# Reordering the start of the expert loop: the scaled-residual matmuls are split by token tile and interleaved with the first experts, with matching ScalarE order

A Trainium2 kernel in raw Bass, reviewed for correctness before it was run.

## The reference

~~~python
import math
import jax, jax.numpy as jnp
from jax import lax
import numpy as np
D_MODEL = 1024
BATCH = 1
SEQ = 256
DEPTH = 2
DN_ALPHA = (2 * DEPTH) ** 0.25
DN_BETA = (8 * DEPTH) ** -0.25
LN_EPS = 1e-5
CONV_WIDTH = D_MODEL // 2
CONV_GROUPS = 8
CONV_TAPS = 3
LRU_WIDTH = D_MODEL // 2
LRU_HEADS = 8
LRU_HEAD_DIM = LRU_WIDTH // LRU_HEADS
LRU_CONV_TAPS = 4
LRU_C = 8.0
L0_IN_COLS = 3 * CONV_WIDTH + 2 * LRU_WIDTH
N_HEADS = 16
HEAD_DIM = 64
N_KV_GROUPS = 4
HEADS_PER_GROUP = N_HEADS // N_KV_GROUPS
KV_WIDTH = N_KV_GROUPS * HEAD_DIM
CMP_STRIDE = 16
CMP_BLOCK = 2 * CMP_STRIDE
CMP_HIDDEN = 256
SEL_BLOCK = 64
N_SEL = 16
WINDOW = 512
Q_BLOCK = 128
ROPE_THETA = 10000.0
L1_IN_COLS = N_HEADS * HEAD_DIM + 6 * KV_WIDTH + 3 * N_HEADS
FORCE = 1e4
NEG = -1e30
TINY = 1e-30
N_GROUPS = 4
EXPERTS_PER_GROUP = 8
N_EXPERTS = N_GROUPS * EXPERTS_PER_GROUP
TOP_K = 2
EXPERT_FF = 512
MOE_BLOCK = 256
kernel_name = "hybrid_conv_rglru_nsa_hiermoe_deepnorm"
F32 = jnp.float32
def _layernorm(x, g, b):
    xf = x.astype(F32)
    mu = jnp.mean(xf, -1, keepdims=True)
    var = jnp.mean(jnp.square(xf - mu), -1, keepdims=True)
    y = (xf - mu) * lax.rsqrt(var + LN_EPS)
    return (y * g.astype(F32) + b.astype(F32)).astype(x.dtype)
def _causal_dwconv(x, w):
    taps, S = w.shape[0], x.shape[1]
    xp = jnp.pad(x, ((0, 0), (taps - 1, 0), (0, 0)))
    y = xp[:, 0:S] * w[0]
    for k in range(1, taps):
        y = y + xp[:, k:k + S] * w[k]
    return y
def _rglru(xc, w_a, b_a, w_x, b_x, lam):
    Bn, S, C = xc.shape
    xh = xc.reshape(Bn, S, LRU_HEADS, LRU_HEAD_DIM)
    r = jax.nn.sigmoid((jnp.einsum('bshi,hij->bshj', xh, w_a).reshape(Bn, S, C) + b_a).astype(F32))
    i = jax.nn.sigmoid((jnp.einsum('bshi,hij->bshj', xh, w_x).reshape(Bn, S, C) + b_x).astype(F32))
    log_a = -LRU_C * r * jax.nn.softplus(-lam.astype(F32))
    a = jnp.exp(log_a)
    mult = jnp.sqrt(jnp.maximum(-jnp.expm1(2.0 * log_a), 0.0))
    u = mult * i * xc.astype(F32)
    def comb(left, right):
        a1, b1 = left
        a2, b2 = right
        return a1 * a2, a2 * b1 + b2
    _, h = lax.associative_scan(comb, (a, u), axis=1)
    return h.astype(xc.dtype)
def _even_mixer(x, w_in, conv_w, lru_conv_w, lru_conv_b, w_a, b_a, w_x, b_x, lam, w_out):
    z = x @ w_in
    W = CONV_WIDTH
    bg, cg, hc, gate, xl = jnp.split(z, [W, 2 * W, 3 * W, 3 * W + LRU_WIDTH], axis=-1)
    y_conv = bg * _causal_dwconv(cg * hc, conv_w)
    xc = _causal_dwconv(xl, lru_conv_w) + lru_conv_b
    y_lru = _rglru(xc, w_a, b_a, w_x, b_x, lam) * jax.nn.gelu(gate)
    return jnp.concatenate([y_conv, y_lru], axis=-1) @ w_out
def _rope(x, cos, sin):
    xf = x.astype(F32)
    x1, x2 = jnp.split(xf, 2, axis=-1)
    c = cos[None, :, None, :]
    s = sin[None, :, None, :]
    return jnp.concatenate([x1 * c - x2 * s, x2 * c + x1 * s], axis=-1).astype(x.dtype)
def _masked_softmax(s, mask):
    s = jnp.where(mask, s, NEG)
    s = s - jnp.max(s, axis=-1, keepdims=True)
    p = jnp.exp(s) * mask
    return p / jnp.maximum(jnp.sum(p, axis=-1, keepdims=True), TINY)
def _compress(k, pe, w1, w2):
    Bn, S, G, dk = k.shape
    ch = k.reshape(Bn, S // CMP_STRIDE, CMP_STRIDE, G, dk)
    blocks = jnp.concatenate([ch[:, :-1], ch[:, 1:]], axis=2)
    blocks = blocks + pe[None, None, :, None, :]
    flat = blocks.transpose(0, 1, 3, 2, 4).reshape(Bn, blocks.shape[1], G, CMP_BLOCK * dk)
    return jax.nn.gelu(flat @ w1) @ w2
def _nsa_mixer(x, w_in, cmp_k_pe, cmp_k_w1, cmp_k_w2, cmp_v_pe, cmp_v_w1, cmp_v_w2, w_out):
    Bn, S, _ = x.shape
    G, R, dk = N_KV_GROUPS, HEADS_PER_GROUP, HEAD_DIM
    z = x @ w_in
    qd = N_HEADS * HEAD_DIM
    cuts = [qd + j * KV_WIDTH for j in range(7)]
    q, kc, vc, ks, vs, kw, vw, gl = jnp.split(z, cuts, axis=-1)
    q = q.reshape(Bn, S, N_HEADS, dk)
    kc, vc, ks, vs, kw, vw = [t.reshape(Bn, S, G, dk) for t in (kc, vc, ks, vs, kw, vw)]
    pos = jnp.arange(S, dtype=F32)
    inv = ROPE_THETA ** (-jnp.arange(0, dk, 2, dtype=F32) / dk)
    ang = pos[:, None] * inv[None, :]
    cos, sin = jnp.cos(ang), jnp.sin(ang)
    q = _rope(q, cos, sin)
    kc = _rope(kc, cos, sin)
    ks = _rope(ks, cos, sin)
    kw = _rope(kw, cos, sin)
    gates = jax.nn.sigmoid(gl.astype(F32)).reshape(Bn, S, G, R, 3)
    kcmp = _compress(kc, cmp_k_pe, cmp_k_w1, cmp_k_w2)
    vcmp = _compress(vc, cmp_v_pe, cmp_v_w1, cmp_v_w2)
    n_cmp = kcmp.shape[1]
    n_slc = S // SEL_BLOCK
    n_top = min(N_SEL, n_slc)
    ksb = ks.reshape(Bn, n_slc, SEL_BLOCK, G, dk).transpose(0, 3, 1, 2, 4)
    vsb = vs.reshape(Bn, n_slc, SEL_BLOCK, G, dk).transpose(0, 3, 1, 2, 4)
    kwp = jnp.pad(kw, ((0, 0), (WINDOW, 0), (0, 0), (0, 0)))
    vwp = jnp.pad(vw, ((0, 0), (WINDOW, 0), (0, 0), (0, 0)))
    c_start = jnp.arange(n_cmp) * CMP_STRIDE
    j_idx = jnp.arange(n_slc)
    j_start = j_idx * SEL_BLOCK
    overlap = ((c_start[:, None] < j_start[None, :] + SEL_BLOCK)
               & (c_start[:, None] + CMP_BLOCK > j_start[None, :])).astype(F32)
    scale = HEAD_DIM ** -0.5
    bidx = jnp.arange(Bn)[:, None, None, None]
    gidx = jnp.arange(G)[None, :, None, None]
    def block(qi):
        qs = qi * Q_BLOCK
        t = qs + jnp.arange(Q_BLOCK)
        qb = lax.dynamic_slice_in_dim(q, qs, Q_BLOCK, 1).reshape(Bn, Q_BLOCK, G, R, dk)
        gb = lax.dynamic_slice_in_dim(gates, qs, Q_BLOCK, 1)
        s_c = jnp.einsum('bqgrd,bcgd->bgrqc', qb, kcmp).astype(F32) * scale
        m_c = (c_start + CMP_BLOCK - 1)[None, :] <= t[:, None]
        p_c = _masked_softmax(s_c, m_c)
        o_c = jnp.einsum('bgrqc,bcgd->bqgrd', p_c.astype(x.dtype), vcmp)
        imp = jnp.einsum('bgrqc,cj->bgqj', p_c, overlap)
        bt = t // SEL_BLOCK
        forced = ((j_idx[None, :] == 0) | (j_idx[None, :] == bt[:, None])
                  | (j_idx[None, :] == bt[:, None] - 1))
        future = j_idx[None, :] > bt[:, None]
        imp = jnp.where(forced, FORCE, jnp.where(future, -FORCE, imp))
        _, sel = lax.top_k(imp, n_top)
        ksel = ksb[bidx, gidx, sel]
        vsel = vsb[bidx, gidx, sel]
        s_s = jnp.einsum('bqgrd,bgqnkd->bgrqnk', qb, ksel).astype(F32) * scale
        kpos = sel[..., None] * SEL_BLOCK + jnp.arange(SEL_BLOCK)
        m_s = (kpos <= t[None, None, :, None, None]).reshape(Bn, G, 1, Q_BLOCK, n_top * SEL_BLOCK)
        p_s = _masked_softmax(s_s.reshape(Bn, G, R, Q_BLOCK, n_top * SEL_BLOCK), m_s)
        p_s = p_s.reshape(Bn, G, R, Q_BLOCK, n_top, SEL_BLOCK).astype(x.dtype)
        o_s = jnp.einsum('bgrqnk,bgqnkd->bqgrd', p_s, vsel)
        kwb = lax.dynamic_slice_in_dim(kwp, qs, WINDOW + Q_BLOCK, 1)
        vwb = lax.dynamic_slice_in_dim(vwp, qs, WINDOW + Q_BLOCK, 1)
        wpos = qs - WINDOW + jnp.arange(WINDOW + Q_BLOCK)
        m_w = ((wpos[None, :] <= t[:, None]) & (wpos[None, :] > t[:, None] - WINDOW)
               & (wpos[None, :] >= 0))
        s_w = jnp.einsum('bqgrd,bkgd->bgrqk', qb, kwb).astype(F32) * scale
        p_w = _masked_softmax(s_w, m_w).astype(x.dtype)
        o_w = jnp.einsum('bgrqk,bkgd->bqgrd', p_w, vwb)
        o = gb[..., 0:1] * o_c + gb[..., 1:2] * o_s + gb[..., 2:3] * o_w
        return o.astype(x.dtype).reshape(Bn, Q_BLOCK, N_HEADS * dk)
    out = lax.map(block, jnp.arange(S // Q_BLOCK))
    out = out.transpose(1, 0, 2, 3).reshape(Bn, S, N_HEADS * dk)
    return out @ w_out
def _hier_moe(x, w_rg, b_rg, w_re, b_re, w_gate, w_up, w_down):
    Bn, S, D = x.shape
    T = Bn * S
    xf = x.reshape(T, D)
    tok_ar = jnp.arange(T)
    lg = (xf @ w_rg).astype(F32) + b_rg.astype(F32)
    pg = jax.nn.softmax(lg, axis=-1)
    g_star = jnp.argmax(lg, axis=-1)
    p_grp = pg[tok_ar, g_star][:, None]
    le = ((xf @ w_re).astype(F32) + b_re.astype(F32)).reshape(T, N_GROUPS, EXPERTS_PER_GROUP)
    pe = jax.nn.softmax(le[tok_ar, g_star], axis=-1)
    v, idx = lax.top_k(pe, TOP_K)
    w = p_grp * v / jnp.sum(v, axis=-1, keepdims=True)
    e = g_star[:, None] * EXPERTS_PER_GROUP + idx
    A = T * TOP_K
    e_flat = e.reshape(A)
    w_flat = w.reshape(A)
    tok = jnp.repeat(tok_ar, TOP_K)
    order = jnp.argsort(e_flat)
    e_s, tok_s, w_s = e_flat[order], tok[order], w_flat[order]
    counts = jnp.bincount(e_flat, length=N_EXPERTS)
    starts = jnp.cumsum(counts) - counts
    padded = (counts + MOE_BLOCK - 1) // MOE_BLOCK * MOE_BLOCK
    pad_end = jnp.cumsum(padded)
    pad_start = pad_end - padded
    dest = pad_start[e_s] + jnp.arange(A) - starts[e_s]
    n_blocks = -(-A // MOE_BLOCK) + N_EXPERTS
    P = n_blocks * MOE_BLOCK
    xs = jnp.zeros((P, D), x.dtype).at[dest].set(xf[tok_s])
    block_e = jnp.minimum(jnp.searchsorted(pad_end, jnp.arange(n_blocks) * MOE_BLOCK, side='right'),
                          N_EXPERTS - 1)
    def expert_block(args):
        xb, eb = args
        h = jax.nn.silu(xb @ w_gate[eb]) * (xb @ w_up[eb])
        return h @ w_down[eb]
    ys = lax.map(expert_block, (xs.reshape(n_blocks, MOE_BLOCK, D), block_e)).reshape(P, D)
    y = jnp.zeros((T, D), x.dtype).at[tok_s].add(ys[dest] * w_s[:, None].astype(x.dtype))
    return y.reshape(Bn, S, D)
def _moe_params(key, prefix):
    k = jax.random.split(key, 7)
    D = D_MODEL
    return {
        prefix + "router_group_w": jax.random.normal(k[0], (D, N_GROUPS), F32) * D ** -0.5,
        prefix + "router_group_b": jax.random.normal(k[1], (N_GROUPS,), F32) * 0.01,
        prefix + "router_expert_w": jax.random.normal(k[2], (D, N_EXPERTS), F32) * D ** -0.5,
        prefix + "router_expert_b": jax.random.normal(k[3], (N_EXPERTS,), F32) * 0.01,
        prefix + "expert_w_gate": jax.random.normal(k[4], (N_EXPERTS, D, EXPERT_FF), F32) * D ** -0.5,
        prefix + "expert_w_up": jax.random.normal(k[5], (N_EXPERTS, D, EXPERT_FF), F32) * D ** -0.5,
        prefix + "expert_w_down": jax.random.normal(k[6], (N_EXPERTS, EXPERT_FF, D), F32)
        * (EXPERT_FF ** -0.5 * DN_BETA),
    }
def _ln_params(key, prefix):
    k1, k2 = jax.random.split(key)
    return {prefix + "_g": 1.0 + 0.02 * jax.random.normal(k1, (D_MODEL,), F32),
            prefix + "_b": 0.02 * jax.random.normal(k2, (D_MODEL,), F32)}
def setup_inputs(seed: int = 0) -> dict:
    key = jax.random.key(seed)
    ks = jax.random.split(key, 32)
    D = D_MODEL
    p = {}
    p["x"] = jax.random.normal(ks[0], (BATCH, SEQ, D), F32)
    p["l0_w_in"] = jax.random.normal(ks[1], (D, L0_IN_COLS), F32) * D ** -0.5
    p["l0_conv_w"] = jax.random.normal(ks[2], (CONV_TAPS, CONV_WIDTH), F32) * CONV_TAPS ** -0.5
    p["l0_lru_conv_w"] = jax.random.normal(ks[3], (LRU_CONV_TAPS, LRU_WIDTH), F32) * LRU_CONV_TAPS ** -0.5
    p["l0_lru_conv_b"] = jax.random.normal(ks[4], (LRU_WIDTH,), F32) * 0.01
    p["l0_lru_w_a"] = jax.random.normal(ks[5], (LRU_HEADS, LRU_HEAD_DIM, LRU_HEAD_DIM), F32) * LRU_HEAD_DIM ** -0.5
    p["l0_lru_b_a"] = jax.random.normal(ks[6], (LRU_WIDTH,), F32) * 0.01
    p["l0_lru_w_x"] = jax.random.normal(ks[7], (LRU_HEADS, LRU_HEAD_DIM, LRU_HEAD_DIM), F32) * LRU_HEAD_DIM ** -0.5
    p["l0_lru_b_x"] = jax.random.normal(ks[8], (LRU_WIDTH,), F32) * 0.01
    u = jax.random.uniform(ks[9], (LRU_WIDTH,), F32, minval=0.9, maxval=0.999)
    a0 = u ** (1.0 / LRU_C)
    p["l0_lru_lambda"] = jnp.log(a0) - jnp.log1p(-a0)
    p["l0_w_out"] = jax.random.normal(ks[10], (CONV_WIDTH + LRU_WIDTH, D), F32) * (D ** -0.5 * DN_BETA)
    p.update(_ln_params(ks[11], "l0_ln1"))
    p.update(_moe_params(ks[12], "l0_"))
    p.update(_ln_params(ks[13], "l0_ln2"))
    ones_kv = jnp.ones((KV_WIDTH,), F32)
    beta_kv = jnp.full((KV_WIDTH,), DN_BETA, F32)
    col_scale = jnp.concatenate([jnp.ones((N_HEADS * HEAD_DIM,), F32), ones_kv, beta_kv, ones_kv, beta_kv,
                                 ones_kv, beta_kv, jnp.ones((3 * N_HEADS,), F32)])
    p["l1_w_in"] = jax.random.normal(ks[14], (D, L1_IN_COLS), F32) * (D ** -0.5) * col_scale[None, :]
    p["l1_cmp_k_pe"] = jax.random.normal(ks[15], (CMP_BLOCK, HEAD_DIM), F32) * 0.02
    p["l1_cmp_k_w1"] = jax.random.normal(ks[16], (CMP_BLOCK * HEAD_DIM, CMP_HIDDEN), F32) * (CMP_BLOCK * HEAD_DIM) ** -0.5
    p["l1_cmp_k_w2"] = jax.random.normal(ks[17], (CMP_HIDDEN, HEAD_DIM), F32) * CMP_HIDDEN ** -0.5
    p["l1_cmp_v_pe"] = jax.random.normal(ks[18], (CMP_BLOCK, HEAD_DIM), F32) * 0.02
    p["l1_cmp_v_w1"] = jax.random.normal(ks[19], (CMP_BLOCK * HEAD_DIM, CMP_HIDDEN), F32) * (CMP_BLOCK * HEAD_DIM) ** -0.5
    p["l1_cmp_v_w2"] = jax.random.normal(ks[20], (CMP_HIDDEN, HEAD_DIM), F32) * CMP_HIDDEN ** -0.5
    p["l1_w_out"] = jax.random.normal(ks[21], (N_HEADS * HEAD_DIM, D), F32) * (D ** -0.5 * DN_BETA)
    p.update(_ln_params(ks[22], "l1_ln1"))
    p.update(_moe_params(ks[23], "l1_"))
    p.update(_ln_params(ks[24], "l1_ln2"))
    return p
def reference(x,
              l0_w_in, l0_conv_w, l0_lru_conv_w, l0_lru_conv_b, l0_lru_w_a, l0_lru_b_a, l0_lru_w_x,
              l0_lru_b_x, l0_lru_lambda, l0_w_out, l0_ln1_g, l0_ln1_b,
              l0_router_group_w, l0_router_group_b, l0_router_expert_w, l0_router_expert_b,
              l0_expert_w_gate, l0_expert_w_up, l0_expert_w_down, l0_ln2_g, l0_ln2_b,
              l1_w_in, l1_cmp_k_pe, l1_cmp_k_w1, l1_cmp_k_w2, l1_cmp_v_pe, l1_cmp_v_w1, l1_cmp_v_w2,
              l1_w_out, l1_ln1_g, l1_ln1_b,
              l1_router_group_w, l1_router_group_b, l1_router_expert_w, l1_router_expert_b,
              l1_expert_w_gate, l1_expert_w_up, l1_expert_w_down, l1_ln2_g, l1_ln2_b):
    mixers = (
        lambda h: _even_mixer(h, l0_w_in, l0_conv_w, l0_lru_conv_w, l0_lru_conv_b, l0_lru_w_a, l0_lru_b_a,
                              l0_lru_w_x, l0_lru_b_x, l0_lru_lambda, l0_w_out),
        lambda h: _nsa_mixer(h, l1_w_in, l1_cmp_k_pe, l1_cmp_k_w1, l1_cmp_k_w2, l1_cmp_v_pe, l1_cmp_v_w1,
                             l1_cmp_v_w2, l1_w_out),
    )
    norms1 = ((l0_ln1_g, l0_ln1_b), (l1_ln1_g, l1_ln1_b))
    norms2 = ((l0_ln2_g, l0_ln2_b), (l1_ln2_g, l1_ln2_b))
    moes = ((l0_router_group_w, l0_router_group_b, l0_router_expert_w, l0_router_expert_b,
             l0_expert_w_gate, l0_expert_w_up, l0_expert_w_down),
            (l1_router_group_w, l1_router_group_b, l1_router_expert_w, l1_router_expert_b,
             l1_expert_w_gate, l1_expert_w_up, l1_expert_w_down))
    for layer in range(DEPTH):
        x = _layernorm(DN_ALPHA * x + mixers[layer](x), *norms1[layer])
        x = _layernorm(DN_ALPHA * x + _hier_moe(x, *moes[layer]), *norms2[layer])
    return x
_drawn_inputs = setup_inputs
def setup_inputs(seed=0):
    import zlib
    import numpy as np
    out = dict(_drawn_inputs(seed))
    spreads = {}
    factors = {'l0_lru_conv_b': 7.359,
     'l0_lru_b_a': 64.0,
     'l0_lru_b_x': 64.0,
     'l0_router_group_b': 8.0,
     'l0_router_expert_b': 25.598,
     'l1_cmp_k_pe': 31.119,
     'l1_cmp_k_w1': 5.682,
     'l1_cmp_k_w2': 4.39,
     'l1_cmp_v_pe': 23.327,
     'l1_router_group_b': 64.0,
     'l1_router_expert_b': 31.259,
     'l1_ln2_g': 8.158,
     'l1_ln2_b': 7.805,
     'l0_ln2_g': 2.708}
    for name, (base, spread) in spreads.items():
        noise = np.random.default_rng([zlib.crc32(name.encode()), seed]).standard_normal(out[name].shape)
        drawn = base * np.exp(spread * noise) if base else spread * noise
        out[name] = __import__('jax').numpy.asarray(drawn.astype(out[name].dtype))
    for name, factor in factors.items():
        out[name] = (out[name] * factor).astype(out[name].dtype)
    return out
~~~

## The kernel before

This version passed the check below.

Parts that the change does not touch are left out, as marked.

~~~python
import concourse.bass as bass
from concourse import mybir
from contextlib import ExitStack
SEQ, D, FF, NE, NG = 256, 1024, 512, 32, 4
CW = 512
KT = D // 128
NT = SEQ // 128
WIN = 64
NSLOT = 2 * SEQ
NPAD = NSLOT + WIN
NWIN = SEQ // WIN
ALPHA = (2 * 2) ** 0.25
LN_EPS = 1e-5
NH, DK, NKV = 16, 64, 4
NBLK = SEQ // 16 - 1
NB = NBLK + 1
SCALE = DK ** -0.5
TINY = 1e-30
RING = 9
GL = 48
L0_COLS = [4 * CW, 3 * CW, CW, 2 * CW, 0]
L0_UNITS = 7
L1_UNITS = 9
MIX_BASE = [0, L0_UNITS + 3 * NE]
EXP_BASE = [L0_UNITS, L0_UNITS + 3 * NE + L1_UNITS]
L1_COLS = [2, 3, 4, 0, 1]
C_ID, C_UP, C_ONE, C_CAUS, C_IOTA, C_EPS, C_ROW, C_ALPHA = 0, 128, 256, 384, 512, 1024, 1025, 1026
N_CONST = 1154
A_ROPE, A_CMPA, A_CMPM, A_OWN, N_ATT = 0, 128, 160, 192, 200
P_CONV, P_LCONV, P_LCB, P_BA, P_BX, P_LAM = 0, 12, 28, 32, 36, 40
N_PARAM = 44
def program(nc, a, out):
    f32, i32, u32 = mybir.dt.float32, mybir.dt.int32, mybir.dt.uint32
    ALU, ACT, AX = mybir.AluOpType, mybir.ActivationFunctionType, mybir.AxisListType
    ctx = ExitStack()
    with ctx:
        def sb(name, shape, dt=f32):
            return ctx.enter_context(nc.sbuf_tensor(name, shape, dt))
        def sem(name):
            return ctx.enter_context(nc.semaphore(name))
# ... lines 41 to 59 left out
        bank = [ctx.enter_context(nc.psum_tensor(f"bank{i}", [128, 512], f32)) for i in range(8)]
# ... lines 61 to 117 left out
        P = w_(2048, 1536).rearrange("p (n s) -> p n s", n=3)
# ... lines 119 to 121 left out
        GB = [2048, 9600]
        S = {n: sem(n) for n in (
# ... lines 124 to 126 left out
            "router_ps gneg_ready gexp_done eneg_ready eexp_done assign_ready pos_ps slot_ready pick_ready "
            "gather_ps gather_act gather_dve rows_ps rows_evac sel_zeroed offs_ready colid_ready xw_ready gu_done gu_evac turn_done "
            "silu_done h_ready down_done y_evac sel_ready sel_half eq_done sc_out dve_step act_step "
            "z1_done z1_evac z1_rope gl_done gT_ready gl_evac kdup_done ct_ps ct_evac blk_zeroed blk_ready cmp1_done cmp1_gelu hc_ps hc_evac cmp2_done "
            "kc_zeroed kc_evac vbd_ready kT_ps kpad_zeroed kpad_ready qT_ps qT_evac sc_cmp pc_sub pc_exp pc_ready pcT_ps pcT_evac "
# ... lines 132 to 136 left out
        UNITS = 24
# ... lines 138 to 142 left out
        GATHER = [0, 1, 7, 2, 3, 0, 1, 7]
        def resid(q, t, h):
            return bank[7 if (q, t, h) == (2, 0, 0) else 2 * t + h][:, :]
        BLOCK_END = [3, 7, 15, 23]
        PT = [ring[:, (MIX_BASE[1] + 5 + i) % RING, :] for i in range(2)]
# ... lines 148 to 168 left out
        def _(sp):
# ... lines 170 to 181 left out
            for L in range(2):
# ... lines 183 to 223 left out
                def expert_loads(e, r):
                    for k, src in enumerate(expert_srcs(L, e)):
                        used = ("gu_done", "gu_done", "down_done")[k]
                        sp.wait_ge(S[used], NE * L + e - 2)
                        load(EXP_BASE[L] + 3 * r + k, src)
                with sp.Fori(0, 9) as i:
                    for r in range(3):
                        e = sp.snap(i * 3 + 3 + r)
# ... lines 232 to 235 left out
                most = sp.value_load(mxi[0:1, 0:1], min_val=0, max_val=SEQ)
                with sp.If(most > WIN):
                    v = ovf[L]
                    sp.wait_ge(S["down_done"], NE * L + NE - 1)
# ... lines 240 to 246 left out
                    again(0)
                    with sp.Fori(1, NE) as e:
                        again(sp.snap(e + 0))
                    sp.wait_ge(v["down"], NE * (NWIN - 1))
# ... lines 251 to 255 left out
        def _(pool):
# ... lines 257 to 265 left out
            for L in range(2):
# ... lines 267 to 306 left out
                pool.wait_ge(S["gather_ps"], 10 * (L + 1))
                pool.wait_ge(S["gather_act"], 5 * (L + 1))
                pool.wait_ge(S["gather_dve"], 5 * (L + 1))
                pool.wait_ge(S["pads_zeroed"], 3 + L)
                pool.wait_ge(S["offs_ready"], L + 1)
# ... lines 312 to 314 left out
                window(1, S["xw_ready"])()
                with pool.Fori(2, NE) as e:
                    copy = window(e, S["xw_ready"])
                    pool.wait_ge(S["gu_done"], e + NE * L)
                    copy()
                pool.wait_ge(S["gu_done"], NE * (L + 1))
                most = pool.value_load(mxi[0:1, 0:1], min_val=0, max_val=SEQ)
                with pool.If(most > WIN):
                    with pool.Fori(0, NE) as e:
                        for w in range(1, NWIN):
                            window(e + NE * w, ovf[L]["xw"])()
                            pool.wait_ge(ovf[L]["gu"], e * (NWIN - 1) + w)
        @block.tensor
        def _(pe):
# ... lines 329 to 388 left out
            def mixer1():
# ... lines 390 to 464 left out
                def scores(n):
                    t, x, j, us = unit_of(n)
                    N = 512 // len(us)
# ... lines 468 to 547 left out
                        pe.wait_ge(S["o_evac"], 2)
                        m = n - (UNITS - 4)
                        project_out(1, oT, 0, 0, range(2 * m, 2 * m + 2))
                values(3)
                project_out(1, oT, 0, 1)
                pe.wait_ge(S["o_evac"], 4)
                project_out(1, oT, 1, 0)
                project_out(1, oT, 1, 1)
            def moe(L):
                for t in range(NT):
                    transpose_x(t, S["x_ready"], 4 * L + t + 1)
                    pe.wait_ge(S["router_loaded"], 16 * (L + 1))
                    pe.wait_ge(S["xT_evac"], 4 * (2 * L) + 2 * t + 2)
                    for k in range(KT):
                        last = mm(bank[0][:, 64 * t:64 * t + 36], moe_xT[:, k, 128 * t:128 * t + 128], wr[:, k, :],
                                  start=(k == 0), stop=(k == KT - 1))
                last.then_inc(S["router_ps"], 1)
                am = rt[:, 256:320].rearrange("p (t e) -> p t e", t=NT)
                pe.wait_ge(S["assign_ready"], L + 1)
                mm(bank[1][:, 0:64], upper, am.rearrange("p t e -> p (t e)"), start=True, stop=False)
                mm(bank[1][:, 32:64], ones, am[:, 0, :], start=False, stop=True)
                mm(bank[1][:, 64:96], ones, am[:, 0, :], start=True, stop=False)
                mm(bank[1][:, 64:96], ones, am[:, 1, :], start=False, stop=True).then_inc(S["pos_ps"], 1)
                pe.wait_ge(S["pick_ready"], 2 * L + 1)
                for c in range(KT):
                    for t in range(NT):
                        last = mm(bank[2 + c // 4][:, 128 * (c % 4):128 * (c % 4) + 128], x_tok[:, t, 128 * c:128 * c + 128],
                                  pick[:, t, 0:128], start=(t == 0), stop=(t == NT - 1))
                    if c % 4 == 3:
                        last.then_inc(S["gather_ps"], 1)
                def gather(c):
                    for t in range(NT):
                        last = mm(bank[GATHER[c]][:, 0:384], x_tok[:, t, 128 * c:128 * c + 128], pick[:, t, 128:512],
                                  start=(t == 0), stop=(t == NT - 1))
                    last.then_inc(S["gather_ps"], 1)
                pe.wait_ge(S["pick_ready"], 2 * L + 2)
                gather(0)
                gather(1)
                def gate_up(wg, wu, s, window=xw):
                    for k in range(KT):
                        mm(bank[4][0:64, :], window[:, k, :], wg[:, k, :], start=(k == 0), stop=(k == KT - 1))
                        last = mm(bank[4][64:128, :], window[:, k, :], wu[:, k, :], start=(k == 0), stop=(k == KT - 1))
                    last.then_inc(s, 1)
                def turn(s):
                    for c in range(4):
                        last = tr(bank[5][:, 128 * c:128 * c + 128], gu[:, 128 * c:128 * c + 128], ident)
                    last.then_inc(s, 1)
                def down(wd, hin, s):
                    for k in range(4):
                        mm(bank[6][0:64, :], hin[:, k, :], wd[:, k, 0:512], start=(k == 0), stop=(k == 3))
                        last = mm(bank[6][64:128, :], hin[:, k, :], wd[:, k, 512:1024], start=(k == 0), stop=(k == 3))
                    last.then_inc(s, 1)
                def scatter(s, end=False, extra=False):
                    for t in range(NT):
                        for h in range(2):
                            last = mm(bank[2 * t + h][:, :], sel[h][:, 128 * t:128 * t + 128], yw, start=False, stop=end,
                                      skip_group_check=extra)
                            if end:
                                last.then_inc(S["resid_ps"], 1)
                    if not end:
                        last.then_inc(s, 1)
                def arrive(n0, i, k):
                    pe.wait_ge(full[slot_of(n0)], i * 16 + arrived(n0))
                    return ring[:, slot_of(n0), :].rearrange("p (k c) -> p k c", k=k)
                def expert_in(e, r, i):
                    pe.wait_ge(S["xw_ready"], e + (NE - 1) * L)
                    wg, wu = [arrive(EXP_BASE[L] + 3 * r + k, i, KT) for k in range(2)]
                    gate_up(wg, wu, S["gu_done"])
                def expert_turn(e):
                    pe.wait_ge(S["gu_evac"], e + (NE * L + 1))
                    turn(S["turn_done"])
                def expert_down(e, r, i):
                    pe.wait_ge(S["h_ready"], e + (NE * L + 1))
                    down(arrive(EXP_BASE[L] + 3 * r + 2, i, 4), hT, S["down_done"])
                def expert_out(e, end=False):
                    pe.wait_ge(S["y_evac"], e + (NE * L + 1))
                    pe.wait_ge(S["sel_ready"], e + (NE * L + 1))
                    scatter(S["sc_out"], end)
                pe.wait_ge(S["gather_act"], 5 * L + 1)
                pe.wait_ge(S["gather_dve"], 5 * L + 1)
                gate_up(arrive(EXP_BASE[L], 0, KT), arrive(EXP_BASE[L] + 1, 0, KT), S["gu_done"], xsT[:, :, 0:WIN])
                gather(2)
                gather(3)
                expert_turn(0)
                gather(4)
                pe.wait_ge(S["gather_act"], 5 * L + 2)
                gather(5)
                expert_down(0, 0, 0)
                pe.wait_ge(S["gather_dve"], 5 * L + 2)
                gather(6)
                pe.wait_ge(S["gather_act"], 5 * L + 3)
                gather(7)
                pe.wait_ge(S["gather_dve"], 5 * L + 3)
                pe.wait_ge(S["gather_act"], 5 * L + 4)
                for n in range(2):
                    for c in range(2):
                        for t in range(NT):
                            last = mm(bank[2 + n][:, 256 * c + 128 * t:256 * c + 128 * t + 128],
                                      slotw[:, n, c, t:t + 1].to_broadcast([128, 128]), ident, start=True, stop=True)
                    last.then_inc(S["rows_ps"], 1)
                expert_in(1, 1, 0)
                pe.wait_ge(S["rows_evac"], 2 * (L + 1))
                pe.wait_ge(S["gather_act"], 5 * (L + 1))
                pe.wait_ge(S["gather_dve"], 5 * (L + 1))
                for t in range(NT):
                    for h in range(2):
                        mm(bank[2 * t + h][:, :], alpha, x_tok[:, t, 512 * h:512 * h + 512], start=True, stop=False)
                expert_turn(1)
                expert_out(0)
                expert_in(2, 2, 0)
                expert_down(1, 1, 0)
                expert_turn(2)
                expert_out(1)
                with pe.Fori(0, 9) as i:
                    for r in range(3, 6):
                        expert_in(i * 3 + r, r, i)
                        expert_down(i * 3 + (r - 1), r - 1, i)
                        expert_turn(i * 3 + r)
                        expert_out(i * 3 + (r - 1))
                expert_in(30, 30, 0)
                expert_down(29, 29, 0)
                expert_turn(30)
                expert_out(29)
                expert_down(30, 30, 0)
                expert_in(31, 31, 0)
                expert_turn(31)
                expert_out(30)
                pe.wait_ge(S["h_ready"], NE * (L + 1))
                most = pe.value_load(mxi[0:1, 0:1], min_val=0, max_val=SEQ)
                with pe.If(most > WIN):
                    v = ovf[L]
                    wg, wu = [ring[:, slot_of(EXP_BASE[L] + k), :].rearrange("p (k c) -> p k c", k=KT) for k in range(2)]
                    wd = ring[:, slot_of(EXP_BASE[L] + 2), :].rearrange("p (k c) -> p k c", k=4)
                    with pe.Fori(0, NE) as e:
                        for n in ("gate_in", "up_in", "down_in"):
                            pe.wait_ge(v[n], e * 16 + 16)
                        for w in range(1, NWIN):
                            c = e * (NWIN - 1) + w
                            pe.wait_ge(v["xw"], c)
                            gate_up(wg, wu, v["gu"])
                            pe.wait_ge(v["gu_evac"], c)
                            turn(v["turn"])
                            pe.wait_ge(v["h"], c)
                            down(wd, hT2, v["down"])
                            pe.wait_ge(v["y_evac"], c)
                            pe.wait_ge(v["sel"], 2 * c)
                            scatter(v["out"], extra=True)
                expert_down(31, 31, 0)
                expert_out(31, end=True)
            pe.wait_ge(S["ident_loaded"], 16)
            mixer0()
            pe.wait_ge(S["consts_loaded"], 16)
            moe(0)
            mixer1()
            moe(1)
        @block.scalar
        def _(act):
            fn = nc.scalar.activation
            act.dma_start(par[:, :], a["params"]).then_inc(S["params_loaded"], 16)
            def evac_T(dst, s_ps, base, s_done, banks=(4, 5, 6, 7)):
                for t in range(NT):
                    for hf in range(2):
                        act.wait_ge(s_ps, base + 2 * t + hf + 1)
                        fn(dst[:, 4 * hf:4 * hf + 4, 128 * t:128 * t + 128],
                           bank[banks[2 * t + hf]][:, :].rearrange("p (c t) -> p c t", c=4), ACT.Copy).then_inc(s_done, 1)
            def layernorm(q):
                act.wait_ge(S["consts_loaded"], 16)
                for t in range(NT):
                    act.wait_ge(S["var_ready"], 2 * q + t + 1)
                    fn(sd[:, t:t + 1], mv[:, t, 1:2], ACT.Sqrt, bias=eps).then_inc(S["sd_ready"], 1)
            def mixer0():
                for b in (0, 2):
                    act.wait_ge(S["x0T_ps"], b + 1)
                    fn(xT0[:, 0:4, 64 * b:64 * b + 128], bank[b][:, :].rearrange("p (c t) -> p c t", c=4), ACT.Copy).then_inc(S["x0T_act"], 1)
                act.wait_ge(S["softplus_e"], 1)
                fn(sp_t[:, 2, :], sp_t[:, 1, :], ACT.Exp, scale=-1.0).then_inc(S["act_step"], 1)
                act.wait_ge(S["pads_zeroed"], 1)
                for b in range(2):
                    act.wait_ge(S["z0_done"], b + 1)
                    for c in (2 * b, 2 * b + 1):
                        last = fn(xl[:, c, 3:259], bank[4 + c][:, 0:256], ACT.Copy)
                    last.then_inc(S["z0_act"], 1)
                for b in range(2):
                    act.wait_ge(S["z0_done"], 2 + b + 1)
                    fn(gate[:, 2 * b:2 * b + 2, :], bank[2 + b][:, :].rearrange("p (c t) -> p c t", c=2), ACT.Gelu_apprx_tanh).then_inc(S["z0_act"], 1)
                for g in range(8):
                    act.wait_ge(S["gate_ps"], g // 2 + 1)
                    dst = (rg if g < 4 else ig)[:, g % 4, :]
                    bias = par[:, (P_BA if g < 4 else P_BX) + g % 4:(P_BA if g < 4 else P_BX) + g % 4 + 1]
                    fn(dst, bank[4 + g // 2][:, 256 * (g % 2):256 * (g % 2) + 256], ACT.Sigmoid, bias=bias).then_inc(S["gate_sig"], 1)
                act.wait_ge(S["softplus_done"], 1)
                act.wait_ge(S["gate_sig"], 8)
                for c in range(4):
                    fn(th[:, c, :], rg[:, c, :], ACT.Tanh, scale=sp_t[:, 4, c:c + 1]).then_inc(S["lru_T"], 1)
                act.wait_ge(S["lru_T"], 4)
                for c in range(4):
                    fn(rg[:, c, :], rg[:, c, :], ACT.Exp, scale=sp_t[:, 5, c:c + 1]).then_inc(S["lru_exp"], 1)
                act.wait_ge(S["lru_m2"], 1)
                fn(th[:, :, :], th[:, :, :], ACT.Sqrt, scale=2.0).then_inc(S["lru_mult"], 1)
                act.wait_ge(S["pads_zeroed"], 2)
                for b in range(2):
                    act.wait_ge(S["z0_done"], 4 + b + 1)
                    fn(cghc[:, 2 * b:2 * b + 2, 2:258], bank[b][:, :].rearrange("p (c t) -> p c t", c=2), ACT.Copy).then_inc(S["z0_act"], 1)
            def mixer1():
                evac_T(xT1, S["xT_ps"], 4, S["xT_evac"])
                def chunk(c, t):
                    act.wait_ge(S["z1_done"], 2 * c + t + 1)
                    bk = bank[2 * (c % 2) + t]
                    if c >= 3:
                        fn(qz[:, t, c - 3].rearrange("p j u d -> p u j d"),
                           bk[:, :].rearrange("p (u j d) -> p u j d", u=2, j=4), ACT.Copy).then_inc(S["z1_evac"], 1)
# ... lines 759 to 792 left out
                chunk(3, 0)
                chunk(3, 1)
                chunk(4, 0)
                chunk(4, 1)
                for b in range(2):
                    act.wait_ge(S["kT_ps"], b + 1)
                    for u in range(2):
                        if b == 0:
                            act.wait_ge(S["z1_done"], 10)
                            act.wait_ge(S["kpad_zeroed"], 2)
                        fn(kpad[64 * u:64 * u + 64, :, u, b, :], bank[5 + b][64 * u:64 * u + 64, :].rearrange("p (a t) -> p a t", a=2),
                           ACT.Copy).then_inc(S["kpad_ready"], 1)
                def evac_q(t, x, b):
                    act.wait_ge(S["qT_ps"], 2 * x + t + 1)
                    fn(qT[:, t, x].rearrange("p j q -> p (j q)"), bank[b][:, :], ACT.Copy).then_inc(S["qT_evac"], 1)
                act.wait_ge(S["cmp1_done"], 1)
                act.wait_ge(S["gl_evac"], 4)
                fn(hc, bank[7][:, 0:256], ACT.Gelu_apprx_tanh).then_inc(S["cmp1_gelu"], 1)
                evac_q(0, 0, 2)
                evac_q(1, 0, 3)
                act.wait_ge(S["cmp2_done"], 1)
                act.wait_ge(S["kc_zeroed"], 1)
                for u in range(2):
                    fn(kcbd[64 * u:64 * u + 64, :, u, :], bank[5][64 * u:64 * u + 64, 0:64].rearrange("p (a u c) -> p a u c", a=2, u=2)[:, :, u, :],
                       ACT.Copy).then_inc(S["kc_evac"], 1)
                evac_q(0, 1, 4)
                evac_q(1, 1, 3)
                def exps(n):
                    k = 4 if n < 8 else 2
                    W = 512 // k
                    act.wait_ge(S["nm_ready"], n + 1)
                    if n == 0:
                        act.wait_ge(S["qT_ps"], 4)
                    if n >= 3:
                        act.wait_ge(S["pt_ps"], n - 2)
                    for i in range(k):
                        last = fn(P[:, n % 3, W * i:W * i + W], bank[n % 3][:, W * i:W * i + W], ACT.Exp, scale=SCALE,
                                  bias=asm[:, n % 3, 4 + i:5 + i], accum_out=asm[:, n % 3, 8 + i:9 + i])
                    last.then_inc(S["p_exp"], 1)
                def evac(n):
                    t, x, j, us = unit_of(n)
                    at = 512 * j if t == 0 else 512 * (2 * j + us[0])
                    act.wait_ge(S["pt_ps"], n + 1)
                    if t == 1:
                        act.wait_ge(S["pv_done"], x + 1)
                    fn(PT[x][:, at:at + 512], bank[3 + n % 2][:, :], ACT.Copy).then_inc(S["pt_evac"], 1)
                for n in range(3):
                    exps(n)
                for n in range(UNITS):
                    evac(n)
                    if n + 3 < UNITS:
                        exps(n + 3)
                    if n == 0:
                        act.wait_ge(S["pc_sub"], 1)
                        fn(pc, pc, ACT.Exp).then_inc(S["pc_exp"], 1)
                    if n == 3:
                        act.wait_ge(S["pcT_ps"], 1)
                        fn(pcT.rearrange("p t a q -> p (t a q)"), bank[7][:, :], ACT.Copy).then_inc(S["pcT_evac"], 1)
            def moe(L):
                evac_T(moe_xT, S["xT_ps"], 8 * L, S["xT_evac"])
                for t in range(NT):
                    act.wait_ge(S["gneg_ready"], L + 1)
                    fn(rt[:, 640 + 4 * t:644 + 4 * t], rt[:, 0:72].rearrange("p (t c) -> p t c", t=NT)[:, t, 0:4], ACT.Exp,
                       bias=rt[:, 120 + t:121 + t], accum_out=rt[:, 122 + t:123 + t]).then_inc(S["gexp_done"], 1)
                for t in range(NT):
                    act.wait_ge(S["eneg_ready"], L + 1)
                    fn(rt[:, 144 + 8 * t:152 + 8 * t], rt[:, 128 + 8 * t:136 + 8 * t], ACT.Exp,
                       bias=rt[:, 160 + t:161 + t], accum_out=rt[:, 162 + t:163 + t]).then_inc(S["eexp_done"], 1)
                for t in range(NT):
                    fn(rt[:, 208 + 2 * t:210 + 2 * t], rt[:, 168 + 8 * t:170 + 8 * t], ACT.Exp,
                       bias=rt[:, 160 + t:161 + t]).then_inc(S["eexp_done"], 1)
                act.wait_ge(S["gather_ps"], 10 * L + 1)
                fn(xsT[:, 0:4, 0:128], bank[2][:, :].rearrange("p (c s) -> p c s", c=4), ACT.Copy).then_inc(S["gather_act"], 1)
                def gathered(c):
                    act.wait_ge(S["gather_ps"], 10 * L + 3 + c)
                    fn(xsT[:, c, 128:NSLOT], bank[GATHER[c]][:, 0:384], ACT.Copy).then_inc(S["gather_act"], 1)
                gathered(0)
                act.wait_ge(S["gu_done"], NE * L + 1)
                fn(gu, bank[4][:, :], ACT.Copy).then_inc(S["gu_evac"], 1)
                gathered(2)
                def silu(hout, s):
                    fn(hout, bank[5][:, :].rearrange("p (k u s) -> p k u s", k=4, u=2)[:, :, 0, :], ACT.Silu).then_inc(s, 1)
                def gate_up_out(e):
                    act.wait_ge(S["gu_done"], e + (NE * L + 1))
                    fn(gu, bank[4][:, :], ACT.Copy).then_inc(S["gu_evac"], 1)
                def down_out(e):
                    act.wait_ge(S["down_done"], e + (NE * L + 1))
                    fn(yw, bank[6][:, :], ACT.Copy).then_inc(S["y_evac"], 1)
                def gated(e):
                    act.wait_ge(S["turn_done"], e + (NE * L + 1))
                    silu(hT, S["silu_done"])
                gated(0)
                gathered(4)
                gathered(6)
                for n in range(2):
                    act.wait_ge(S["rows_ps"], 2 * L + n + 1)
                    fn(rows[:, n].rearrange("p c t -> p (c t)"), bank[2 + n][:, :], ACT.Copy).then_inc(S["rows_evac"], 1)
                down_out(0)
                gate_up_out(1)
                gated(1)
                with act.Fori(2, NE - 1) as e:
                    gate_up_out(e)
                    down_out(e - 1)
                    gated(e)
                down_out(NE - 2)
                gate_up_out(NE - 1)
                gated(NE - 1)
                most = act.value_load(mxi[0:1, 0:1], min_val=0, max_val=SEQ)
                with act.If(most > WIN):
                    v = ovf[L]
                    with act.Fori(0, NE) as e:
                        for w in range(1, NWIN):
                            c = e * (NWIN - 1) + w
                            act.wait_ge(v["gu"], c)
                            fn(gu, bank[4][:, :], ACT.Copy).then_inc(v["gu_evac"], 1)
                            act.wait_ge(v["turn"], c)
                            silu(hT2, v["silu"])
                            act.wait_ge(v["down"], c)
                            fn(yw, bank[6][:, :], ACT.Copy).then_inc(v["y_evac"], 1)
                down_out(NE - 1)
            mixer0()
            layernorm(0)
            moe(0)
            layernorm(1)
            mixer1()
            layernorm(2)
            moe(1)
            layernorm(3)
        @block.vector
        def _(dve):
            v = nc.vector
            st = Steps(dve, S["dve_step"])
            step, settle = st.step, st.settle
            def layernorm(q):
                L, which = q // 2, q % 2
                g, b = gb_view(L, which)
                if q == 0:
                    dve.wait_ge(S["x_loaded"], 16)
                for t in range(NT):
                    xt = x_tok[:, t, :]
                    for h in range(2):
                        dve.wait_ge(S["resid_ps"], 4 * q + 2 * t + h + 1)
                        xs = x_tok[:, t, 512 * h:512 * h + 512]
                        if which == 0:
                            step(v.scalar_tensor_tensor(xs, xs, ALPHA, resid(q, t, h), ALU.mult, ALU.add))
                            settle()
                        else:
                            xs = bank[2 * t + h][:, :]
                        step(v.bn_stats(stats[:, t, h, :], xs))
                    settle()
                    v.bn_aggr(mv[:, t, :], stats[:, t, :, :].rearrange("p h s -> p (h s)")).then_inc(S["var_ready"], 1)
                    dve.wait_ge(S["var_ready"], 2 * q + t + 1)
                    dve.wait_ge(S[("gb1_loaded", "gb2_loaded")[which]], 32 * (L + 1))
                    for h in range(2):
                        xs = x_tok[:, t, 512 * h:512 * h + 512]
                        step(v.scalar_tensor_tensor(xs, bank[2 * t + h][:, :] if which else xs, mv[:, t, 0:1], g[:, 512 * h:512 * h + 512],
                                                    ALU.subtract, ALU.mult))
                    dve.wait_ge(S["sd_ready"], 2 * q + t + 1)
                    step(v.reciprocal(rstd[:, t:t + 1], sd[:, t:t + 1]))
                    settle()
                    v.scalar_tensor_tensor(xt, xt, rstd[:, t:t + 1], b, ALU.mult, ALU.add).then_inc(S["x_ready"], 1)
            def mixer0():
                for b in (1, 3):
                    dve.wait_ge(S["x0T_ps"], b + 1)
                    v.tensor_copy(xT0[:, 4:8, 64 * b - 64:64 * b + 64], bank[b][:, :].rearrange("p (c t) -> p c t", c=4)).then_inc(S["x0T_dve"], 1)
                dve.wait_ge(S["params_loaded"], 16)
                lam = par[:, P_LAM:P_LAM + 4]
                step(v.tensor_scalar(sp_t[:, 0, :], lam, -1.0, 0.0, ALU.mult, ALU.max))
                step(v.tensor_scalar(sp_t[:, 3, :], lam, -1.0, None, ALU.mult))
                settle()
                v.tensor_tensor(sp_t[:, 1, :], lam, sp_t[:, 3, :], ALU.max).then_inc(S["softplus_e"], 1)
                dve.wait_ge(S["act_step"], 1)
                y, s_, s2, p = sp_t[:, 2, :], sp_t[:, 1, :], sp_t[:, 3, :], sp_t[:, 4, :]
                step(v.tensor_scalar(p, y, 2.0, None, ALU.add))
                settle()
                step(v.reciprocal(s2, p))
                settle()
                step(v.tensor_tensor(s_, y, s2, ALU.mult))
                settle()
                step(v.tensor_tensor(s2, s_, s_, ALU.mult))
                settle()
                step(v.tensor_scalar(p, s2, 1.0 / 17, 1.0 / 15, ALU.mult, ALU.add))
                for c in (13, 11, 9, 7, 5, 3, 1):
                    settle()
                    step(v.tensor_tensor(p, p, s2, ALU.mult))
                    settle()
                    step(v.tensor_scalar(p, p, 1.0 / c, None, ALU.add))
                settle()
                step(v.tensor_tensor(p, p, s_, ALU.mult))
                settle()
                step(v.scalar_tensor_tensor(s2, p, 2.0, sp_t[:, 0, :], ALU.mult, ALU.add))
                settle()
                step(v.tensor_scalar(sp_t[:, 4, :], s2, 8.0, None, ALU.mult))
                v.tensor_scalar(sp_t[:, 5, :], s2, -8.0, None, ALU.mult).then_inc(S["softplus_done"], 1)
                settle()
                for c in range(4):
                    dve.wait_ge(S["z0_act"], c // 2 + 1)
                    step(v.tensor_scalar(xc[:, c, :], xl[:, c, 0:256], par[:, P_LCONV + 4 * c:P_LCONV + 4 * c + 1],
                                         par[:, P_LCB + c:P_LCB + c + 1], ALU.mult, ALU.add))
                for k in range(1, 4):
                    settle()
# ... lines 994 to 1163 left out
            def moe(L):
# ... lines 1165 to 1263 left out
                dve.wait_ge(S["gather_ps"], 10 * L + 2)
                v.tensor_copy(xsT[:, 4:8, 0:128], bank[3][:, :].rearrange("p (c s) -> p c s", c=4)).then_inc(S["gather_dve"], 1)
                for w in range(NWIN):
                    step(v.tensor_scalar(offw[:, w, :], offs, float(WIN * w), float(NSLOT), ALU.add, ALU.min))
# ... lines 1268 to 1274 left out
                for c in range(1, KT, 2):
# ... lines 1276 to 1278 left out
                    dve.wait_ge(S["gather_ps"], 10 * L + 3 + c)
                    v.tensor_copy(xsT[:, c, 128:NSLOT], bank[GATHER[c]][:, 0:384]).then_inc(S["gather_dve"], 1)
                used = rt[:, 320:448].rearrange("p (w e) -> p w e", w=NWIN)
                for w in range(NWIN):
# ... lines 1283 to 1288 left out
                settle()
                dve.wait_ge(S["rows_evac"], 2 * (L + 1))
                dve.wait_ge(S["sel_zeroed"], 2 * (L + 1))
                def select(w, e, s_eq, eq_done, s):
# ... lines 1293 to 1299 left out
                def expert(e, last=False):
                    dve.wait_ge(S["silu_done"], e + (NE * L + 1))
                    times_up(hT, S["h_ready"])
                    if not last:
                        dve.wait_ge(S["sc_out"], e + (NE - 1) * L)
                        select(0, e, S["eq_done"], e * 2 + (2 * NE * L + 2), (S["sel_half"], S["sel_ready"]))
                select(0, 0, S["eq_done"], 2 * NE * L + 2, (S["sel_half"], S["sel_ready"]))
                with dve.Fori(1, NE - 1) as e:
                    expert(e)
                expert(NE - 1, last=True)
                most = dve.value_load(mxi[0:1, 0:1], min_val=0, max_val=SEQ)
                with dve.If(most > WIN):
                    vo = ovf[L]
                    dve.wait_ge(S["sc_out"], (NE - 1) * (L + 1))
                    with dve.Fori(0, NE) as e:
                        for w in range(1, NWIN):
                            c = e * (NWIN - 1) + w
# ... lines 1317 to 1319 left out
                            dve.wait_ge(vo["out"], c)
                dve.wait_ge(S["sc_out"], (NE - 1) * (L + 1))
                select(0, NE - 1, S["eq_done"], 2 * NE * (L + 1), (S["sel_half"], S["sel_ready"]))
            mixer0()
# ... lines 1324 to 1331 left out
def constants():
    import numpy as np
    c = np.zeros((128, N_CONST), np.float32)
    i = np.arange(128)
# ... lines 1336 to 1344 left out
def attention_constants():
    import numpy as np
    c = np.zeros((128, N_ATT), np.float32)
    i = np.arange(128)
# ... lines 1349 to 1358 left out
def kernel(**inputs):
    import numpy as np
    import concourse.bacc as bacc
    from concourse.bass_utils import run_bass_kernel_spmd as run
    x = {k: np.ascontiguousarray(np.asarray(v)) for k, v in inputs.items()}
    def channels(v):
# ... lines 1365 to 1389 left out
    aps = {k: nc.dram_tensor("in_" + k, v.shape, mybir.dt.from_np(v.dtype), kind="ExternalInput").ap()
           for k, v in arrays.items()}
    out = nc.dram_tensor("out", (1, SEQ, D), mybir.dt.float32, kind="ExternalOutput").ap()
# ... lines 1393 to 1396 left out
~~~

## The change

The change fills TensorE idle time between the token gather and the steady expert loop. The `alpha * x` matmuls that open the residual accumulators are split per token tile. Tile 0 (banks 0 and 1) is issued before expert 1's gate/up, and tile 1 (banks 2 and 3) after the slot rows have been evacuated. Expert 1's down projection and expert 2's gate/up move ahead of expert 0's scatter, and ScalarE peels its `e = 2` trip so that `yw` is overwritten only after that scatter has read it.

~~~diff
--- before.py
+++ after.py
@@ -644,19 +644,20 @@
                         for t in range(NT):
                             last = mm(bank[2 + n][:, 256 * c + 128 * t:256 * c + 128 * t + 128],
                                       slotw[:, n, c, t:t + 1].to_broadcast([128, 128]), ident, start=True, stop=True)
                     last.then_inc(S["rows_ps"], 1)
-                expert_in(1, 1, 0)
-                pe.wait_ge(S["rows_evac"], 2 * (L + 1))
-                pe.wait_ge(S["gather_act"], 5 * (L + 1))
-                pe.wait_ge(S["gather_dve"], 5 * (L + 1))
-                for t in range(NT):
+                def alpha_x(t):
                     for h in range(2):
                         mm(bank[2 * t + h][:, :], alpha, x_tok[:, t, 512 * h:512 * h + 512], start=True, stop=False)
+                pe.wait_ge(S["gather_dve"], 5 * L + 4)
+                alpha_x(0)
+                expert_in(1, 1, 0)
                 expert_turn(1)
+                pe.wait_ge(S["rows_evac"], 2 * (L + 1))
+                alpha_x(1)
+                expert_down(1, 1, 0)
+                expert_in(2, 2, 0)
                 expert_out(0)
-                expert_in(2, 2, 0)
-                expert_down(1, 1, 0)
                 expert_turn(2)
                 expert_out(1)
                 with pe.Fori(0, 9) as i:
                     for r in range(3, 6):
@@ -889,9 +890,13 @@
                     fn(rows[:, n].rearrange("p c t -> p (c t)"), bank[2 + n][:, :], ACT.Copy).then_inc(S["rows_evac"], 1)
                 down_out(0)
                 gate_up_out(1)
                 gated(1)
-                with act.Fori(2, NE - 1) as e:
+                gate_up_out(2)
+                act.wait_ge(S["sc_out"], (NE - 1) * L + 1)
+                down_out(1)
+                gated(2)
+                with act.Fori(3, NE - 1) as e:
                     gate_up_out(e)
                     down_out(e - 1)
                     gated(e)
                 down_out(NE - 2)
~~~

## The check

The check is the build for the chip, then a run in the instruction-level simulator with its race detector on. The run must end, and the outputs must be finite and agree with the reference within bounds. The ways it can end:

A. it passes
B. a data race: two accesses to the same memory (SBUF, PSUM or DRAM) that nothing orders, a PSUM bank conflict among them
C. a semaphore race: a wait that different increments can meet, or an increment or clear that is not ordered with a wait and can change what the wait sees
D. deadlock or hang: instructions wait on each other for ever, whether the build finds the cycle, the simulator stops, or the run times out
E. NaN or inf turns up in an output or on the way
F. wrong values: finite, but they differ from the reference by more than the check allows
G. a read of memory that was never written or still holds another tile's data, or an access out of bounds
H. the build refuses the kernel: no space, an operand or instruction that the hardware rules do not allow, or a check of the builder such as low-precision accumulation
I. the chip stops the program with an error

## The review, before the run

**Banks 0 and 1 before `alpha_x(0)` (highest risk).** `GATHER = [0, 1, 7, 2, 3, 0, 1, 7]`, so the last gather into bank 0 is chunk 5 and the last into bank 1 is chunk 6. Odd chunks are evacuated by VectorE and even chunks by ScalarE.

- `gather_dve` in a layer counts: bank 3 → 1, c=1 → 2, c=3 → 3, c=5 → 4, c=7 → 5.
- `gather_act` counts: bank 2 → 1, `gathered(0)` → 2, `gathered(2)` → 3, `gathered(4)` → 4, `gathered(6)` → 5.
- The unchanged waits confirm this numbering. `gather(5)` reuses bank 0 after `gather_act` 5L+2, and `gather(7)` reuses bank 7 after `gather_act` 5L+3.

`alpha_x(0)` writes bank 0 (h=0) and bank 1 (h=1). The new wait, `gather_dve` at `5 * L + 4`, covers chunk 5 in bank 0. Bank 1 needs `gather_act` at 5L+5. TensorE has waited only for 5L+4, before the rows matmuls, and that is `gathered(4)` on bank 3. The old code waited for `5 * (L + 1)` on both semaphores, and that wait is gone.

**Looking for an indirect order on bank 1.**
- Pool waits for `gather_act` 5(L+1) before `window(1, ...)`, so `xw_ready` would carry the order. But `expert_in(1, 1, 0)` now follows `alpha_x(0)`.
- `rows_evac` comes after `gathered(6)` in ScalarE's program, but TensorE waits for it only before `alpha_x(1)`.
- `h_ready` for expert 0 goes back to `gated(0)`, which ScalarE runs before `gathered(4)`.
- VectorE's c=5 copy needs gather 5, which precedes gather 6. The three lines left out of that loop probably hold expert 0's `times_up`; nothing suggests a wait on chunk 6.

So ScalarE's read `fn(xsT[:, c, 128:NSLOT], bank[GATHER[c]][:, 0:384], ...)` at c=6 and TensorE's `start=True` write of bank 1 are unordered, on all partitions and overlapping columns 0 to 383. The Trainium skill's PSUM page, "PSUM — Partial Sum Buffer", says such a pair needs a semaphore. In time the read probably finishes first, because eight rows matmuls and the h=0 matmul stand between. The values may therefore be right, but a detector that follows semaphores should report the pair in layer 0.

**Banks 2 and 3.** `alpha_x(1)` follows `rows_evac` 2(L+1), after both row copies. Safe.

**`yw`.** `expert_down(1)` now precedes `expert_out(0)`, so `down_done` no longer protects `yw`. The new `act.wait_ge(S["sc_out"], (NE - 1) * L + 1)` does. `sc_out` gains 31 per layer, so the value is exact. Safe.

**Banks 4, 5, 6 and `gu`, `hT`.**
- `gate_up(2)` follows `turn(1)`, which waited for `gu_evac`.
- `down(1)` waits for `h_ready`, which follows `gated(1)`, itself after `down_out(0)` on ScalarE.
- `turn(2)` and `gated(2)` follow `down(1)`.
- `gate_up_out(2)` waits for a `gu_done` issued after `turn(1)`.

All safe.

**Deadlock.** ScalarE waits for scatter 0. That needs `y_evac` from `down_out(0)`, already issued, and `sel_ready` from `select(0, 0)`, which needs only `rows_evac` and `sel_zeroed`. `gu_done` for expert 2 needs window 2, which needs expert 1's gate/up. VectorE issues expert 1's `h_ready` before it waits for scatter 0. No cycle.

**Trip counts.** The peeled e=2 plus `Fori(3, NE - 1)` cover 2 to 30. `down_out` runs 0 to 31 once each.

**Bank 7.** Its removed wait does no harm: Pool still waits for all five VectorE evacuations before making windows, and `xw_ready` carries that to TensorE.

**Accumulation and numerics.** Each residual bank is opened by one `start=True` matmul before any scatter, with no other matmul in that bank between. Shapes, dtypes and sums are unchanged.

**Least trusted place:** `pe.wait_ge(S["gather_dve"], 5 * L + 4)` followed by `alpha_x(0)`.

A 8%, B 86%, C 1%, D 2%, E 0.5%, F 1%, G 0.5%, H 0.5%, I 0.5%.

Forecast: B.

## The result

The version failed with a data race.

~~~text
PsumBankConflict: PSUM bank conflict (core 0): PE WRITE(bank1) and the earlier Activation READ(bank1) both use PSUM bank 1, partitions 0-31, and nothing orders them: the earlier instruction is Activation instruction #48 and engine PE is only synchronized with Activation instructions through #47. Two engines may not access one 2048-byte PSUM bank within the same 32-partition quadrant at the same time, reads included and whether or not their bytes overlap (here partitions 0-127 on Activation and 0-127 on PE): the bank is one single-ported RAM per partition and the hardware does not arbitrate. On trn2 the NEFF runs to completion and NRT reports TRAINIUM_NC_ERROR_TYPE_PSUM_COLLISION (NRT_EXEC_COMPLETED_WITH_ERR, code 1004), a colliding read can return corrupted data and a colliding Activation or DVE write is mostly dropped; measured for every pairing of a PE write, an Activation read or write and a DVE read or write in one block, clean across quadrants and across banks. Order the two with a semaphore wait, or put them on different banks. (neuron-cc's scheduler fences such pairs, in a pass concourse does not run; Tile serializes the accesses to each PSUM bank.)
Prior Instruction I-2782 : ACT Activation wait:S[gather_ps]>=9 out=[dt.float32@work_set+3584:[[12560, 128], [1, 384]]] in=[dt.float32@bank1_set:[[512, 128], [1, 384]], 0, 1, 0] func=ActivationFunctionType.Copy  update:S[gather_act]++1
Current Instruction I-1065 :  PE Matmult out=[dt.float32@bank1_set:[[512, 128], [1, 512]]] in=[dt.float32@x_tok_set+512:[[2048, 128], [1, 512]], dt.float32@cst_set+1026:[[1154, 128], [1, 128]]] start_tensor_calc=True stop_tensor_calc=False tile_size=(128, 128) tile_position=(0, 0) 
~~~

## The repair

A later version passed the same check. Against the failing version:

~~~diff
--- before.py
+++ after.py
@@ -643,18 +643,19 @@
                     for c in range(2):
                         for t in range(NT):
                             last = mm(bank[2 + n][:, 256 * c + 128 * t:256 * c + 128 * t + 128],
                                       slotw[:, n, c, t:t + 1].to_broadcast([128, 128]), ident, start=True, stop=True)
                     last.then_inc(S["rows_ps"], 1)
                 def alpha_x(t):
                     for h in range(2):
                         mm(bank[2 * t + h][:, :], alpha, x_tok[:, t, 512 * h:512 * h + 512], start=True, stop=False)
                 pe.wait_ge(S["gather_dve"], 5 * L + 4)
+                pe.wait_ge(S["gather_act"], 5 * (L + 1))
                 alpha_x(0)
                 expert_in(1, 1, 0)
                 expert_turn(1)
                 pe.wait_ge(S["rows_evac"], 2 * (L + 1))
                 alpha_x(1)
                 expert_down(1, 1, 0)
                 expert_in(2, 2, 0)
                 expert_out(0)
                 expert_turn(2)
~~~

## Why

**The fault.** `alpha_x(0)` opens the residual accumulators of tile 0 with `start=True` matmuls into `bank[2 * t + h]`, which is bank 0 for h=0 and bank 1 for h=1. Both banks still served the gather shortly before. With `GATHER = [0, 1, 7, 2, 3, 0, 1, 7]`, chunk 5 is the last in bank 0 and chunk 6 the last in bank 1.

Two different engines empty them. VectorE takes the odd chunks, so chunk 5 brings `gather_dve` to 5L+4. ScalarE takes the even chunks through `gathered(c)`, so `gather_act` stands at 5L+4 after `gathered(4)` and at 5L+5 only after `gathered(6)`.

The change waits only for `pe.wait_ge(S["gather_dve"], 5 * L + 4)`. That covers bank 0. For bank 1 the last wait on ScalarE is the unchanged `pe.wait_ge(S["gather_act"], 5 * L + 4)` before the rows matmuls, one increment short.

**The old order.** The earlier version waited for `rows_evac`, for `gather_act` at `5 * (L + 1)` and for `gather_dve` at `5 * (L + 1)` before any alpha matmul. The change moved the `rows_evac` wait below `alpha_x(0)`, dropped the `gather_act` wait and lowered the `gather_dve` one to `5 * L + 4`. It also put `expert_in(1, 1, 0)`, whose `xw_ready` wait follows Pool's wait for all evacuations, after `alpha_x(0)`. No other path closed the gap.

**The message.** The prior instruction is a ScalarE Copy with `wait:S[gather_ps]>=9` and 384 columns of bank 1. `gathered` waits for `10 * L + 3 + c`, so with L=0 this is c=6. The current instruction is a matmul into bank 1 that reads `x_tok_set+512` and `cst_set+1026`. The constant `C_ALPHA` is 1026 and 512 is `512 * h` with t=0, h=1, so it is the second matmul of `alpha_x(0)`.

The text says that PE is synchronized with Activation "only" through #47 and the read is #48. That is one instruction short, as the semaphore count is one short. `gathered(4)` and `gathered(6)` are adjacent in the ScalarE program.

**The repair.** The added line is `pe.wait_ge(S["gather_act"], 5 * (L + 1))` before `alpha_x(0)`. The fifth increment is attached to the `gathered(6)` Copy itself, so TensorE writes bank 1 only after that read has completed. This is a real order between the two accesses and does not merely quiet the detector.

The `gather_dve` wait is still the printed wait that covers chunk 5 in bank 0. The `gathered(6)` increment does not by itself cover VectorE's copy, and TensorE's last earlier wait on `gather_dve`, before the rows matmuls, is for 5L+3.

The rest of the change stays in the passing version and has no part in the fault: `alpha_x(1)` behind `rows_evac`, the earlier `expert_down(1, 1, 0)` and `expert_in(2, 2, 0)`, and the peeled ScalarE trip with its `sc_out` wait.

**Not settled.** The report is from layer 0. The same arithmetic leaves layer 1 one increment short, at 9 against 10, but no message shows it. Whether the failing version's values would have been right is not shown. A repair that moves `alpha_x(0)` behind `expert_in(1, 1, 0)` should also order bank 1 through `xw_ready`; not run.

## On a chip

Yes, if the two accesses meet in time: the skill's PSUM page says a TensorE write and a ScalarE read of one bank and quadrant are not arbitrated, so the run ends with status 1004 and the read can return wrong data for chunk 6 of `xsT`. Whether they would meet is not shown; eight rows matmuls and the h=0 alpha matmul stand between, and no run measured that margin.

## The review in hindsight

The review was right in both letter and place. The deciding step was to map `GATHER` to banks and then number both semaphores separately: "`alpha_x(0)` writes bank 0 (h=0) and bank 1 (h=1). The new wait, `gather_dve` at `5 * L + 4`, covers chunk 5 in bank 0. Bank 1 needs `gather_act` at 5L+5." The tool reports exactly that pair, the c=6 Copy and the t=0, h=1 matmul, with PE synchronized one Activation instruction short of the Copy.

It then tried to rescue the version through `xw_ready`, `rows_evac`, `h_ready` and VectorE's copies before concluding. That matters because `xw_ready` does carry the order, only too late now that `expert_in(1, 1, 0)` stands after `alpha_x(0)`. It also kept apart the likely timing and what the semaphores guarantee, which is why it did not drift towards wrong values or a pass.

The places it called safe, such as `yw` behind `sc_out` and banks 2 and 3 behind `rows_evac`, stand unchanged in the version that passed.

## What to carry to other kernels

When a block that writes several PSUM banks is moved ahead of its old waits, list for each bank the last access by every other engine and the exact semaphore value after that access. Banks that rotate among consumers on different engines need an order against each engine, by a direct wait or a chain of waits; a wait on one engine's counter does not by itself cover the other's. Check too whether a call that used to stand in front carried an order through its own wait, since moving the block past it can drop that order.
